# A change to a kernel

A Trainium2 kernel in raw Bass. Each change is traced through the code before it is run; then its result is given, and at the end why.

## The inputs

From the reference program:

~~~python
D_MODEL = 2048
BATCH = 1
SEQ = 256
DEPTH = 1
HEAD_DIM = 128
N_HEADS_FOX = 8
N_HEADS_DIL = 8
DIL_PATTERNS = ((128, 1), (512, 4), (2048, 16))
Q_BLOCK = 128
D_FF = 5632
CONV_WIDTH = 3
EPS = 1e-6
NEG_INF = -1e30
W_FOX = N_HEADS_FOX * HEAD_DIM
W_DIL = N_HEADS_DIL * HEAD_DIM
IN_SPLITS = (W_FOX, W_FOX, W_FOX, N_HEADS_FOX, W_DIL, W_DIL, W_DIL, D_MODEL, D_MODEL)
IN_COLS = sum(IN_SPLITS)
kernel_name = "hybrid_fox_dilated_convffn"
_drawn_inputs = setup_inputs
def setup_inputs(seed: int = 0) -> dict:
    key = jax.random.key(seed)
    ks = jax.random.split(key, 20)
    f32 = jnp.float32
    def nrm(k, shape, scale):
        return jax.random.normal(k, shape, f32) * scale
    return {
        "x": jax.random.normal(ks[0], (BATCH, SEQ, D_MODEL), f32),
        "g_attn": 1.0 + nrm(ks[1], (DEPTH, D_MODEL), 0.02),
        "w_in": nrm(ks[2], (DEPTH, D_MODEL, IN_COLS), D_MODEL ** -0.5),
        "b_forget": 3.0 + nrm(ks[3], (DEPTH, N_HEADS_FOX), 0.5),
        "g_q_fox": 1.0 + nrm(ks[4], (DEPTH, N_HEADS_FOX, HEAD_DIM), 0.02),
        "g_k_fox": 1.0 + nrm(ks[5], (DEPTH, N_HEADS_FOX, HEAD_DIM), 0.02),
        "g_q_dil": 1.0 + nrm(ks[6], (DEPTH, N_HEADS_DIL, HEAD_DIM), 0.02),
        "g_k_dil": 1.0 + nrm(ks[7], (DEPTH, N_HEADS_DIL, HEAD_DIM), 0.02),
        "w_br_fox": nrm(ks[8], (DEPTH, W_FOX, D_MODEL), W_FOX ** -0.5),
        "w_br_dil": nrm(ks[9], (DEPTH, W_DIL, D_MODEL), W_DIL ** -0.5),
        "w_out": nrm(ks[10], (DEPTH, D_MODEL, D_MODEL), D_MODEL ** -0.5),
        "g_ffn": 1.0 + nrm(ks[11], (DEPTH, D_MODEL), 0.02),
        "w_up": nrm(ks[12], (DEPTH, D_MODEL, 2 * D_FF), D_MODEL ** -0.5),
        "w_conv": nrm(ks[13], (DEPTH, CONV_WIDTH, 2 * D_FF), CONV_WIDTH ** -0.5),
        "b_conv": nrm(ks[14], (DEPTH, 2 * D_FF), 0.02),
        "w_down": nrm(ks[15], (DEPTH, D_FF, D_MODEL), D_FF ** -0.5),
    }
def setup_inputs(seed=0):
    import zlib
    import numpy as np
    out = dict(_drawn_inputs(seed))
    spreads = {}
    factors = {'g_attn': 6.108,
     'g_q_fox': 8.0,
     'g_k_fox': 8.0,
     'g_q_dil': 8.0,
     'g_k_dil': 8.0,
     'g_ffn': 3.962,
     'b_conv': 3.969}
    for name, (base, spread) in spreads.items():
        noise = np.random.default_rng([zlib.crc32(name.encode()), seed]).standard_normal(out[name].shape)
        drawn = base * np.exp(spread * noise) if base else spread * noise
        out[name] = __import__('jax').numpy.asarray(drawn.astype(out[name].dtype))
    for name, factor in factors.items():
        out[name] = (out[name] * factor).astype(out[name].dtype)
    return out
~~~

## The kernel

This version passes the check below. Parts that the changes do not touch are left out, as marked.

~~~python
import numpy as np
from contextlib import ExitStack
import concourse.bass as bass
from concourse import mybir
P = 128
SEQ = 256
RT = SEQ // P
DM = 2048
HD = 128
NHEADS = 16
D_FF = 5632
NB = 512
KU = 2
UNIT = KU * NB
UPR = 8
KT = DM // P
# ... lines 17 to 22 left out
BLOCKS = D_FF // NB
CT = NB // P
RING = 6
QU = 2
HK = KU * QU
GATE_UNIT = 24
PAIRS = 7
QK = 3
PLAIN = UPR - 2 * QU
LATE = 4
STEPS = ("P3", "P1", "P7", "P6", "P5", "P2", "P4")
QX = 2 * QU
# ... lines 35 to 42 left out
def uses_before(i, q):
    return (PAIRS + 1 if q < QU else 0) + i - first_block(q)
def added_before(i, q):
    before = 2 * PAIRS + 2 if q < QU else 0
    return before + sum(1 if fourth_by_transfer(b, q) else 2 for b in range(first_block(q), i))
def by_transfer_before(i, q):
    return sum(fourth_by_transfer(b, q) for b in range(first_block(q), i))
def fourth_by_transfer(i, q):
    return i < FULL or i >= WHOLE and q in (0, QX - 1)
# ... lines 52 to 58 left out
    units = []
# ... lines 60 to 75 left out
OUT_UNIT = BR_UNIT + 4 * UPR
def out_units():
# ... lines 78 to 83 left out
    units = third(0) + product("P3") + third(1) + product("P1") + third(2) + product("P7") + product("P6")
    units += plain(0, 0) + product("P5") + plain(0, 1) + plain(1, 0) + product("P2") + plain(0, 2)
    return units + product("P4") + plain(0, 3) + plain(1, 1, 2, 3) + third(*range(3, UPR))
OUTS = out_units()
# ... lines 88 to 90 left out
FF_UNIT = OUT_UNIT + len(OUTS)
GATE_PARTS = ("P3", "P5", "P6")
# ... lines 93 to 104 left out
        unit = GATES[n - GATE_UNIT]
    elif OUT_UNIT <= n < FF_UNIT:
        unit = OUTS[n - OUT_UNIT]
# ... lines 108 to 125 left out
    return (0, 2) if m % 2 else (1, 3)
HEAD_UNITS = [(0, 0), (1, 0), (0, 1), (1, 1)] + [(R, u) for R in range(3) for u in range(UPR) if u > 1 or R == 2]
HEAD_AT = {unit: n for n, unit in enumerate(HEAD_UNITS)}
# ... lines 129 to 134 stand in the diff
        def down(u):
            block = i - 1 if u < LATE else i - 2
            if block < 0 or (i == BLOCKS - 1 and u == LATE - 1):
                return []
            return [("D", block, u)]
        def product(name, of=i):
            return [("S", of, name, q) for q in range(quarters(of))]
# ... lines 142 to 158 left out
        if i >= WHOLE:
            units += product("P3") + down(4) + product("P1") + product("P7") + down(5) + product("P6") + down(6)
            units += down(7) + product("P5") + down(0) + down(1) + product("P2")
            units += product("P4") + down(2) if i == BLOCKS - 1 else down(2) + product("P4") + down(3)
            continue
        units += product("P3") + some("P1", 0) + down(4) + some("P1", 1, 2) + some("P7", 0, 1) + down(5)
        units += some("P7", 2)
        units += product("P6") + down(6) + product("P5") + down(7) + plain(1, 0, 1) + down(0) + down(1)
# ... lines 167 to 178 stand in the diff
SHIFTED = (14, 15)
def seeded(i):
    return 0 <= i < BLOCKS - 2
def seeds_before(i, c):
# ... lines 183 to 188 stand in the diff
    before = raw_use(FF_UNIT - 1)[1] if slot_of(k) < RAW_SLOTS else 0
    return before + sum(slot_of(m) == slot_of(k) for m in range(k + 1))
LAST_OWN = ("P5", "P6", "P3", "P1")
LAST_STEPS = ("P3", "P1", "P6", "P5", "P7")
LAST_AT = {name: len(STEPS) + n + 1 for n, name in enumerate(LAST_STEPS)}
PART_AT = {name: n + 1 for n, name in enumerate(STEPS)}
# ... lines 195 to 198 left out
S_GATT = S_ID + P
S_GFFN = S_GATT + KT
# ... lines 201 to 203 left out
S_WC = S_SEL + 8
# ... lines 205 to 215 left out
def decoder_layer(nc, x, x_t, smalls, consts, w_in, w_fox, w_dil, w_out, w_up, w_down, decay_dram, out):
# ... lines 217 to 224 left out
    out_rows = out.rearrange("b (r p) n -> p (b r) n", p=P)
# ... lines 226 to 228 left out
    with ctx:
        def sb(name, shape, dt=f32):
            return ctx.enter_context(nc.sbuf_tensor(name, shape, dt))
        def sem(name):
            return ctx.enter_context(nc.semaphore(name))
# ... lines 234 to 236 left out
        w_hi = sb("w_hi", [P, RING, KU, NB], f32r)
        w_lo = sb("w_lo", [P, RING, KU, NB], f32r)
# ... lines 239 to 245 left out
        work = sb("work", [P, 8192])
        odd = sb("odd", [P, 3072])
        tmp = sb("tmp", [P, RT, NB])
# ... lines 249 to 252 left out
        wf = sb("wf", [P, 2 * SEQ], f32r)
        st = sb("st", [P, 96])
        acc = ctx.enter_context(nc.psum_tensor("acc", [P, 8, 512], f32))
        bank = [acc[:, i, :] for i in range(8)]
# ... lines 257 to 263 left out
        xr = work[:, 4096:8192].rearrange("p (r n) -> p r n", r=RT)
# ... lines 265 to 280 left out
        silu = work[:, 1024:2048].rearrange("p (j s) -> p j s", j=CT)
# ... lines 282 to 294 left out
        def gate_part(name, kt, parts):
            if name in GATE_PARTS:
                part = parts[:, GATE_PARTS.index(name), kt, :]
                return part[:, 0:P], part[:, P:2 * P]
            if name in ("P1", "P7"):
                part = own[:, ("P1", "P7").index(name), kt, :]
# ... lines 301 to 318 left out
        own_more = own_parts[:, :].rearrange("p (b k s) -> p b k s", b=4, s=2 * P)
        def last_of(name, k):
            if name in LAST_OWN:
                part = own_more[:, LAST_OWN.index(name), k, :]
                return part[:, 0:P], part[:, P:2 * P]
            kt, r = {"P7": (12, 1), "P2": (14, 0), "P4": (14, 1)}[name]
            return actB[:, kt + k, r * P:r * P + P], actB[:, kt + k, SEQ + r * P:SEQ + r * P + P]
        def last_half(name, half):
# ... lines 327 to 332 stand in the diff
            return odd[:, m * HK * P:(m + 1) * HK * P].rearrange("p (k s) -> p k s", k=HK)
        decay_all = work[:, 4096:6144].rearrange("p (h s) -> p h s", s=SEQ)
        decay = work[0:8, 3072:3072 + SEQ]
        key_squares = work[:, 7168:8192].rearrange("p (r n) -> p r n", r=RT)
        key_rows = work[:, 3072:4096].rearrange("p (r n) -> p r n", r=RT)
        def rows_of_heads(nth):
            return key_rows if nth % 2 and nth > 1 else tmp
# ... lines 340 to 365 left out
        x_at = [raw_x[:, q, :] for q in range(QU)] + [raw_at[6], raw_at[4]]
# ... lines 367 to 381 left out
        smalls_in, consts_in, wf_in, x_again, out_done = (
# ... lines 383 to 387 left out
        x_loaded = [sem(f"x_loaded{q}") for q in range(QX)]
        y_loaded = [sem(f"y_loaded{q}") for q in range(QX)]
        x_summed = [sem(f"x_summed{q}") for q in range(QX)]
        y_summed = [sem(f"y_summed{q}") for q in range(QX)]
        hi_done, lo_done, used = sem("hi_done"), sem("lo_done"), sem("unit_used")
# ... lines 393 to 411 left out
        y_added = [sem(f"y_added{q}") for q in range(QX)]
        p1_copied, v_copied, u0_copied, u1_copied = sem("p1_copied"), sem("v_copied"), sem("u0_copied"), sem("u1_copied")
        c11_done, c12_done, c21_done, c22_done = sem("c11_done"), sem("c12_done"), sem("c21_done"), sem("c22_done")
        gate_ready, val_ready, tap2, conv_done, silu_done = (
            sem("gate_ready"), sem("val_ready"), sem("tap2"), sem("conv_done"), sem("silu_done"))
        up_scaled = sem("up_scaled")
        h_made, h_part_hi, h_part_lo = sem("h_made"), sem("h_part_hi"), sem("h_part_lo")
        g_p1, g_v, g_u0, g_u1 = sem("g_p1"), sem("g_v"), sem("g_u0"), sem("g_u1")
        g_c11, g_c12, g_c21, g_c22 = sem("g_c11"), sem("g_c12"), sem("g_c21"), sem("g_c22")
        g_v7, g_sig, kept_hi, kept_lo = (
            sem("g_v7"), sem("g_sig"), sem("kept_hi"), sem("kept_lo"))
        a_ready, a_hi, a_lo, d_added = sem("a_ready"), sem("a_hi"), sem("a_lo"), sem("d_added")
        d_seeded = sem("d_seeded")
        row_max, den_ready, rden_ready, dil_merged, tap1, ss_ready, fa_sum, fa_neg = (
            sem("row_max"), sem("den_ready"), sem("rden_ready"), sem("dil_merged"), sem("tap1"),
# ... lines 427 to 433 stand in the diff
        @block.sync
        def _(sp):
            def load(R, u, col):
# ... lines 437 to 439 left out
                elif n > RAW_SLOTS:
                    sp.wait_ge(lo_done, n - RAW_SLOTS)
# ... lines 442 to 444 left out
            def load_late(n, src):
                if n >= BR_UNIT + RAW_SLOTS:
                    sp.wait_ge(lo_done, n - RAW_SLOTS)
                s = raw_use(n)[0]
                sp.dma_start(raw[:, s, :].rearrange("p (k n) -> p k n", k=KU), src).then_inc(w_loaded[s], 16)
# ... lines 450 to 468 left out
            def load_gate_b11(c, q):
                to = raw_x[:, q, :].rearrange("p (k n) -> p k n", k=KU)
                sp.dma_start(to, pair_tile(0, c, q)).then_inc(x_loaded[q], 16)
            def load_gate_b21(c, q):
                to = raw_x[:, q, :].rearrange("p (k n) -> p k n", k=KU)
                sp.dma_start(to, pair_tile(0, c, QU + q)).then_inc(x_loaded[q], 16)
# ... lines 475 to 479 left out
            def load_b11(i, q):
                sp.dma_start(x_at[q], up_tile(0, i, first_pair(q))).then_inc(x_loaded[q], 16)
            def load_b21(i, q):
                sp.dma_start(x_at[q], up_tile(0, i, second_pair(q))).then_inc(x_loaded[q], 16)
            def load_b22(i, q):
                sp.dma_start(y_at[q], up_tile(1, i, second_pair(q))).then_inc(y_loaded[q], 16)
            def load_unit(unit):
                s = slot_of(LOAD_AT[unit])
                to = raw_at[s]
                if unit[0] == "U":
# ... lines 490 to 495 stand in the diff
                    to = to.rearrange("p (k n) -> p k n", k=KU)
                sp.dma_start(to, src).then_inc(w_loaded[s], 16)
            for u in range(UPR):
# ... lines 499 to 513 left out
            sp.dma_start(xr[:, 0, :], x_rows[:, 0, :]).then_inc(x_in[0], 16)
            for u in range(2, UPR):
                load(1, u, 1024)
                if u == 3:
                    sp.dma_start(xr[:, 1, :], x_rows[:, 1, :]).then_inc(x_in[1], 16)
# ... lines 519 to 558 left out
            def load_out(k):
                unit = OUT_LOADS[k]
                if unit[0] == "G":
                    _, c, side, j = unit
                    src = pair_tile(side, c, 2 * QU + j)
                else:
                    src = pair_tile(2, PAIRS, unit[1])
                s = raw_use(OUT_AT[unit])[0]
                sp.dma_start(raw[:, s, :].rearrange("p (k n) -> p k n", k=KU), src).then_inc(w_loaded[s], 16)
            for k in range(RAW_SLOTS):
                sp.wait_ge(lo_done, OUT_UNIT - RAW_SLOTS + k)
                load_out(k)
            for n, unit in enumerate(OUTS, OUT_UNIT):
                if unit[0] != "H":
                    k = OUT_LOAD_AT[unit] + RAW_SLOTS
                    if k < len(OUT_LOADS):
                        sp.wait_ge(lo_done, n)
# ... lines 576 to 578 left out
                if name == "P5":
                    sp.wait_ge(lo_done, n)
                    load_gate_b21(c, q)
                elif name == "P2":
                    sp.wait_ge(y_added[q], 2 * c + 2)
                    load_b11(0, q)
                elif name == "P4":
                    sp.wait_ge(lo_done, n)
                    load_b22(0, q)
            sp.wait_ge(o_lo, NHEADS)
            for k in range(2):
                load_unit(LOADS[k])
# ... lines 591 to 597 stand in the diff
                        sp.wait_ge(lo_done, n)
                        load_unit(LOADS[k])
                    continue
                _, i, name, q = unit
                if unit == ("S", 1, "P6", 0):
                    sp.wait_ge(lo_done, n)
                    for k in SHIFTED:
                        load_unit(LOADS[next_in_slot(k)])
                if name == "P5":
                    sp.wait_ge(lo_done, n)
                    load_b21(i, q)
                elif name == "P2" and i + 1 < BLOCKS:
                    if fourth_by_transfer(i, q):
                        sp.wait_ge(lo_done, n)
                    else:
                        sp.wait_ge(y_added[q], added_before(i, q) + 2)
                    load_b11(i + 1, q)
                    if i == FULL - 1 and q == QU - 1:
                        sp.wait_ge(part_lo, len(STEPS))
                        load_b11(FULL, QU)
# ... lines 618 to 623 stand in the diff
                    if i == FULL - 1 and q == QU - 1:
                        sp.wait_ge(more_lo, len(STEPS))
                        load_b22(FULL, QU)
# ... lines 627 to 641 stand in the diff
                    for k, kt in enumerate(kts):
                        a_h = act[:, kt, r * P:(r + 1) * P]
                        a_l = act[:, kt, SEQ + r * P:SEQ + (r + 1) * P]
                        o = banks[r][:, :]
                        nc.tensor.matmul(o, lhsT=a_h, rhs=w_hi[:, s, k, :], start=first and k == 0, stop=False,
                                         skip_group_check=onto_seed)
                        nc.tensor.matmul(o, lhsT=a_h, rhs=w_lo[:, s, k, :], start=False, stop=False,
# ... lines 649 to 656 stand in the diff
                s = n % RING
                for r in rows:
                    o = (o0, o1)[r]
                    if r == 1 and u0_wait:
                        pe.wait_ge(u0_copied, u0_wait)
                    for k, kt in enumerate(kts):
                        a_h = act[:, kt, r * P:(r + 1) * P]
                        a_l = act[:, kt, SEQ + r * P:SEQ + (r + 1) * P]
                        nc.tensor.matmul(o, lhsT=a_h, rhs=w_hi[:, s, k, :], start=False, stop=False,
                                         skip_group_check=True)
                        nc.tensor.matmul(o, lhsT=a_h, rhs=w_lo[:, s, k, :], start=False, stop=False,
                                         skip_group_check=True)
                        mm = nc.tensor.matmul(o, lhsT=a_l, rhs=w_hi[:, s, k, :], start=False,
                                              stop=kt == KT - 1, skip_group_check=True)
                if 1 in rows:
                    mm.then_inc(used, 1)
            def product_unit(n, name, q, o, first, last):
                pe.wait_ge(lo_done, n)
                s = n % RING
                for k in range(KU):
                    if q == QX - 1:
                        a_h, a_l = last_of(name, k)
                    else:
                        part = part_of(name)[:, KU * q + k, :] if q < QU else more_of(name)[:, k, :]
                        a_h, a_l = part[:, 0:P], part[:, P:2 * P]
                    nc.tensor.matmul(o, lhsT=a_h, rhs=w_hi[:, s, k, :], start=first and k == 0, stop=False,
                                     skip_group_check=True)
                    nc.tensor.matmul(o, lhsT=a_h, rhs=w_lo[:, s, k, :], start=False, stop=False,
                                     skip_group_check=True)
                    mm = nc.tensor.matmul(o, lhsT=a_l, rhs=w_hi[:, s, k, :], start=False, stop=last and k == KU - 1,
                                          skip_group_check=True)
# ... lines 688 to 1016 left out
            def product(n, i, name, q):
                if q == 0:
# ... lines 1019 to 1028 left out
                    elif name == "P6":
                        pe.wait_ge(p1_copied, i + 1)
                    elif name == "P5":
                        pe.wait_ge(v_copied, i + 1)
                    elif name == "P2":
                        pe.wait_ge(p1_copied, i + 1)
# ... lines 1035 to 1042 left out
                o = bank[{"P3": 1, "P1": 0, "P7": 3, "P6": 0, "P5": 0, "P2": 2, "P4": 3}[name]][:, :]
                product_unit(n, name, q, o, q == 0 and name in ("P3", "P1", "P7"), q == quarters(i) - 1)
            def plain_up(n, i, side, j, rows=(0, 1)):
                if i == 0 and side == 1 and j % 2 == 0:
                    pe.wait_ge(plain_lo, j // 2 + 1)
                kt = KU * (2 * quarters(i) + j)
                o0, o1 = (bank[1], bank[0]) if side else (bank[2], bank[3])
                act = actA if kt < 3 * CT else actB
# ... lines 1051 to 1057 stand in the diff
                if u == 0:
                    pe.wait_ge(a_lo, i + 1)
                if u % 2 == 0:
                    if i == BLOCKS - 2 and c == 2:
                        pe.wait_ge(c12_done, BLOCKS)
# ... lines 1063 to 1081 stand in the diff
                        turn_val(BLOCKS - 1)
                    elif unit[2] == LATE and unit[1] < BLOCKS - 2:
                        turn_val(unit[1] + 1)
                    continue
                if unit[0] == "U":
# ... lines 1087 to 1112 left out
        def _(act):
            def high(n):
                if n >= UNITS:
                    return
                if pair_product(n):
                    _, c, name, q = pair_product(n)
                    src = raw_x[:, q, :] if name in ("P1", "P5", "P2") else raw_y[:, q, :]
                    if name == "P1":
                        act.wait_ge(x_loaded[q], 16 * (2 * c + 1))
                    elif name == "P5":
                        act.wait_ge(x_summed[q], 16 * (c + 1))
                    elif name == "P2":
                        act.wait_ge(x_loaded[q], 16 * (2 * c + 2))
# ... lines 1126 to 1129 left out
                    elif name == "P6":
                        act.wait_ge(y_added[q], 2 * c + 1)
                    else:
                        act.wait_ge(y_added[q], 2 * c + 2)
                elif n < FF_UNIT:
# ... lines 1135 to 1144 stand in the diff
                    blocks = uses_before(i, q)
                    y_sums = blocks + by_transfer_before(i, q)
                    if name == "P1":
                        act.wait_ge(x_loaded[q], 16 * (2 * blocks + 1))
                    elif name == "P5":
                        act.wait_ge(x_summed[q], 16 * (blocks + 1))
                    elif name == "P2":
                        act.wait_ge(x_loaded[q], 16 * (2 * blocks + 2))
# ... lines 1153 to 1156 left out
                    elif name == "P6":
                        act.wait_ge(y_added[q], added_before(i, q) + 1)
                    elif not fourth_by_transfer(i, q):
                        act.wait_ge(y_added[q], added_before(i, q) + 2)
                    else:
                        act.wait_ge(y_summed[q], 16 * (y_sums + 2))
                if n >= RING:
                    act.wait_ge(used, n - RING + 1)
# ... lines 1165 to 1294 left out
            for slot in range(3 * UPR):
# ... lines 1296 to 1302 left out
                if slot in (8, 15, 23):
                    R = (8, 15, 23).index(slot)
# ... lines 1305 to 1532 left out
            def running_sum(n, unit):
# ... lines 1534 to 1554 left out
                elif unit == ("S", i, "P2", QX - 1) and i >= WHOLE:
                    act.wait_ge(used, n + 1)
                    act.wait_ge(val_ready, i)
                    nc.scalar.activation(val[0], bank[2][:, :], ACT.Copy, scale=xrs2[:, 0:1]).then_inc(c11_done, 1)
                elif unit == ("U", i, 0, plain_units(i) - 1):
# ... lines 1560 to 1562 left out
                    nc.scalar.activation(val[0], bank[2][:, :], ACT.Copy, scale=xrs2[:, 0:1]).then_inc(c11_done, 1)
                elif unit == ("U", i, 1, plain_units(i) - 1):
# ... lines 1565 to 1567 left out
                    nc.scalar.activation(gate[1], bank[0][:, :], ACT.Copy, scale=xrs2[:, 1:2]).then_inc(u1_copied, 1)
            def seed_down(i, c):
# ... lines 1570 to 1572 left out
                else:
                    act.wait_ge(d_added, 8 * i + 2 * c)
                nc.scalar.activation(acc[:, 5:7, :], xr[:, :, c * NB:(c + 1) * NB], ACT.Copy).then_inc(d_seeded, 1)
            def down_out(n, unit):
                kind, i = unit[0], unit[1]
                if kind != "D" or unit[2] % 2 == 0:
                    return
                c = unit[2] // 2
                if seeded(i):
                    act.wait_ge(used, n + 1)
                    nc.scalar.activation(xr[:, :, c * NB:(c + 1) * NB], acc[:, 5:7, :], ACT.Copy).then_inc(d_added, RT)
# ... lines 1584 to 1592 stand in the diff
                    x2t_copy(3, bank[4:6])
                    plain_high(3)
                elif unit == ("S", 1, "P7", 1):
                    newest_tap(0, 1)
                elif unit == ("S", 1, "P5", QU - 1):
                    hidden_high(0)
                if unit == ("S", 1, "P6", 1):
                    high(n - 1 + RING)
                if unit != ("S", 1, "P6", 0):
                    high(n + RING)
                if unit == ("S", 0, "P5", QU - 1):
                    x2_squares(3)
# ... lines 1605 to 1610 stand in the diff
                    elif unit == ("D", BLOCKS - 2, LATE):
                        hidden_high(BLOCKS - 1)
                    elif unit[2] == 6 and unit[1] < BLOCKS - 2:
# ... lines 1614 to 1616 left out
                    elif unit == ("D", FULL - 1, 3):
# ... lines 1618 to 1664 left out
        def _(dve):
            def low(n):
                if n >= UNITS:
                    return
                pair = pair_product(n)
                if pair:
                    _, c, name, q = pair
# ... lines 1672 to 1691 stand in the diff
                dve.wait_ge(scores, h + 1)
                parts = ((0, P), (P, 3 * P))
                if dil:
                    nc.vector.tensor_tensor(prob[:, :], bank[4][:, 0:3 * P], bias[:, :], ALU.add).then_inc(biased, 1)
                    dve.wait_ge(biased, h - 7)
                for i, (a, b) in enumerate(parts):
                    if dil:
                        t = nc.vector.reduce_max(mx[:, i:i + 1], prob[:, a:b], AX.X)
                    else:
                        t = nc.vector.tensor_tensor_reduce(out=prob[:, a:b], in0=bank[4][:, a:b], in1=bias[:, a:b],
                                                           scale=1.0, scalar=-3.0e38, op0=ALU.add, op1=ALU.max,
# ... lines 1703 to 1705 left out
                nc.vector.tensor_scalar(nmx, mx, -1.0, None, ALU.mult).then_inc(maxed, 1)
                dve.wait_ge(exped, h + 1)
                if dil:
                    for i, (a, b) in enumerate(parts):
                        t = nc.vector.tensor_tensor_reduce(out=prob[:, a:b], in0=prob[:, a:b], in1=count[:, a:b],
                                                           scale=1.0, scalar=0.0, op0=ALU.mult, op1=ALU.add,
# ... lines 1712 to 1731 left out
            def scaled_low(dst_src, kt, bank_half, gains, done):
                dst, src = dst_src
# ... lines 1734 to 1736 left out
            def part_low(name):
                dve.wait_ge(part_hi, PART_AT[name])
                hi, lo, part = part_of(name)[:, :, 0:P].bitcast(f32), part_of(name)[:, :, P:2 * P], fp32_part[name]
# ... lines 1740 to 2088 left out
            def x2_norm():
                dve.wait_ge(x2_sq, 8)
                nc.vector.tensor_reduce(out=xss, in_=ssp.rearrange("p (r c) -> p r c", r=RT), axis=AX.X,
                                        op=ALU.add).then_inc(sums_x, 1)
                dve.wait_ge(sums_x, 3)
                nc.vector.tensor_scalar(xms, xss, 1.0 / DM, EPS, ALU.mult, ALU.add).then_inc(ms_x, 1)
            def older_tap(i, side, tap):
# ... lines 2096 to 2107 left out
                t.then_inc(tap1 if tap else conv_done, 1)
            def hidden(i):
                dve.wait_ge(silu_done, i + 1)
                dve.wait_ge(conv_done, 2 * i + 2)
                nc.vector.tensor_tensor(silu, conv, silu, ALU.mult).then_inc(a_ready, 1)
            def hidden_low(i):
                dve.wait_ge(a_hi, i + 1)
                nc.vector.tensor_tensor(hidden_of(i)[:, :, SEQ:2 * SEQ], silu, hidden_of(i)[:, :, 0:SEQ].bitcast(f32),
# ... lines 2116 to 2132 stand in the diff
                nc.vector.scalar_tensor_tensor(out=part, in0=o, scalar=scale, in1=part, op0=ALU.mult, op1=ALU.add)\
                    .then_inc(done, 1)
            def empty_banks(n, unit):
                kind, i = unit[0], unit[1]
                if kind == "D" and unit[2] % 2 == 1:
                    if not seeded(i):
                        add_down(n, i, unit[2] // 2)
                    if unit[2] == 1 and FULL <= i + 1 < BLOCKS:
                        dve.wait_ge(u1_copied, i + 2)
                        result(bank[3][:, :], nrs2[:, 1:2], gate[1], c22_done)
                elif unit == ("D", i, 0) and WHOLE <= i + 1 < BLOCKS:
                    dve.wait_ge(u0_copied, i + 2)
                    result(bank[1][:, :], xrs2[:, 0:1], gate[0], c12_done)
                elif unit == ("S", i, "P4", QX - 1) and i >= WHOLE:
                    dve.wait_ge(used, n + 1)
                    dve.wait_ge(v_copied, i + 1)
                    result(bank[3][:, :], xrs2[:, 1:2], val[1], c21_done)
                elif unit == ("D", i, 0) and 0 < i + 1 < FULL:
                    dve.wait_ge(u1_copied, i + 2)
                    result(bank[3][:, :], nrs2[:, 1:2], gate[1], c22_done)
                elif unit == ("U", i, 1, plain_units(i) - 1):
                    dve.wait_ge(used, n + 1)
                    dve.wait_ge(u0_copied, i + 1)
                    dve.wait_ge(up_scaled, 1)
                    result(bank[1][:, :], xrs2[:, 0:1], gate[0], c12_done)
                    if i == 0:
                        dve.wait_ge(u1_copied, 1)
                        dve.wait_ge(nrs_ready, 1)
                        result(bank[3][:, :], nrs2[:, 1:2], gate[1], c22_done)
                elif unit == ("U", 0, 0, 2) or unit == ("U", i, 0, plain_units(i) - 1) and i:
                    dve.wait_ge(used, AT["U", i, 0, plain_units(i) - 1] + 1)
                    dve.wait_ge(v_copied, i + 1)
                    dve.wait_ge(up_scaled, 2)
# ... lines 2166 to 2178 stand in the diff
                        older_tap(BLOCKS - 1, 1, 1)
                        older_tap(BLOCKS - 1, 1, 0)
                        hidden(BLOCKS - 1)
                    elif i == BLOCKS - 2 and u == LATE:
# ... lines 2183 to 2240 left out
        def _(pool):
# ... lines 2242 to 2310 left out
            def add_tile(side, i, kt_pair, to, done):
                nc.gpsimd.dma_start(to, w_up[1 - side, i, kt_pair, :, :], accum_op=ALU.add).then_inc(done, 16)
            for n, unit in enumerate(FFN, FF_UNIT):
# ... lines 2314 to 2316 left out
                if name == "P3":
                    pool.wait_ge(lo_done, n)
                    add_tile(1, i, first_pair(q), y_at[q], y_summed[q])
                elif name == "P7":
                    pool.wait_ge(y_added[q], added_before(i, q) + 1)
                    add_tile(1, i, first_pair(q), x_at[q], x_summed[q])
                elif name == "P6" and fourth_by_transfer(i, q):
                    pool.wait_ge(lo_done, n)
                    add_tile(0, i, second_pair(q), y_at[q], y_summed[q])
# ... lines 2326 to 2331 stand in the diff
    c[:, C_U:C_U + P] = i <= s
    c[:, C_M:C_M + P] = 1.0
    for n, d in enumerate((i - s, i - s + P, i - s)):
        at = slice(n * P, (n + 1) * P)
# ... lines 2336 to 2340 left out
def kernel(x, g_attn, w_in, b_forget, g_q_fox, g_k_fox, g_q_dil, g_k_dil, w_br_fox, w_br_dil, w_out, g_ffn,
# ... lines 2342 to 2344 left out
    def tiles(v):
# ... lines 2346 to 2359 left out
    up = np.ascontiguousarray(np.asarray(w_up)[0].reshape(UPR, KU, P, 2, BLOCKS, NB).transpose(3, 4, 0, 2, 1, 5))
    up = up.reshape(2, BLOCKS, UPR, P, UNIT)
# ... lines 2362 to 2374 left out
~~~

## The check

Each version is built for the chip and then run in the instruction-level simulator with its race detector on. The run must end, and the outputs must be finite and agree with the reference within bounds. A version can fail by a data race, a semaphore race, a deadlock, NaN or inf, wrong values, a read of memory that it has not written, or a refusal by the build. The simulator fills memory that was never written with NaN and refuses most reads of bytes that still belong to an earlier tile.

## Change 1, to the kernel above

~~~diff
--- before.py
+++ after.py
@@ -129,6 +129,13 @@
 ROUND_BANKS = ((2, 3), (0, 1), (2, 3))
 PAIR_LOADS_AT = {14: (1, 0), 17: (1, 1), 20: (0, 0), 23: (0, 1)}
 OUT_BANKS = {"P3": 3, "P1": 0, "P7": 2, "P6": 0, "P5": 0, "P2": 1, "P4": 2}
+TAIL_STEPS = ("P1", "P7", "P6", "P5", "P2", "P4", "P3")
+TAIL_BANKS = {"P1": 4, "P6": 4, "P5": 4, "P7": 7, "P4": 7, "P2": 2, "P3": 5}
+TAIL_TILE = {"P1": 4, "P2": 5, "P3": 7}
+TAIL_SUMS = {"P4": (0, (7, 6, 4, 5)), "P6": (1, (7, 6, 4)), "P7": (2, (7, 6)), "P5": (3, (4, 6))}
+TAIL_PARTS = ("P1", "P7", "P6", "P5", "P3")
+TAIL_MADE = {"P5": 13, "P6": 14, "P7": 15, "P3": 16}
+TAIL_STORES = ((0, 0), (1, 0), (0, 1), (1, 1), (1, 3), (0, 2), (1, 2), (0, 3))
 def ffn_units():
     units = []
     for i in range(BLOCKS):
@@ -167,12 +174,13 @@
         units += some("P2", 0, 1) + some("P4", 0, 1) + some("P2", 2) + some("P4", 2)
         units += plain(0, 0) + down(2) + plain(0, 1) + down(3)
     units += [("D", BLOCKS - 2, u) for u in range(LATE - 1, UPR)]
-    units += [("D", BLOCKS - 1, u) for u in range(UPR)]
+    units += [("D", BLOCKS - 1, u) for u in range(LATE)]
+    units += [("T", BLOCKS - 1, name) for name in TAIL_STEPS]
     return units
 FFN = ffn_units()
 AT = {unit: FF_UNIT + m for m, unit in enumerate(FFN)}
 UNITS = FF_UNIT + len(FFN)
-LOADS = [unit for unit in FFN if unit[0] != "S"]
+LOADS = [unit for unit in FFN if unit[0] in ("U", "D", "O") or unit[0] == "T" and unit[2] in TAIL_TILE]
 LOAD_AT = {unit: m for m, unit in enumerate(LOADS)}
 FIRST_SLOTS = (8, 9, 0, 1, 2, 3)
 SLOTS = 10
@@ -183,6 +191,10 @@
     return 4 * i + c
 def slot_of(k):
     return FIRST_SLOTS[k % len(FIRST_SLOTS)]
+def tail_sum_loads(q):
+    return 2 * uses_before(BLOCKS, q) + 1
+def tail_sum_adds(q):
+    return uses_before(BLOCKS, q) + next(len(tiles) - 1 for at, tiles in TAIL_SUMS.values() if at == q)
 def next_in_slot(k):
     return next((m for m in range(k + 1, len(LOADS)) if slot_of(m) == slot_of(k)), len(LOADS))
 def load_count(k):
@@ -327,6 +339,15 @@
             if name in LAST_OWN:
                 return own_more[:, LAST_OWN.index(name), :, half * P:half * P + P]
             return actB[:, 12:14, half * SEQ + P:half * SEQ + 2 * P]
+        def tail_part(name):
+            if name == "P7":
+                return wf[:, :].rearrange("p (k s) -> p k s", k=KU)
+            return own_more[:, LAST_OWN.index(name), :, :]
+        t11, t21 = silu[:, 0:2, 0:P], silu[:, 0:2, P:SEQ]
+        t12, t22 = silu[:, 2:4, 0:P], silu[:, 2:4, P:SEQ]
+        def tail_sum(m):
+            return work[:, m * KU * P:(m + 1) * KU * P].rearrange("p (k s) -> p k s", k=KU)
+        fp32_tail = {"P1": t11, "P5": tail_sum(0), "P6": tail_sum(1), "P7": tail_sum(2), "P3": tail_sum(3)}
         def hidden_of(i):
             return actA[:, 2 * CT:3 * CT, :] if i % 2 else actA[:, 3 * CT:4 * CT, :]
         def sum_at(m):
@@ -427,7 +448,7 @@
             sem("ss_ready"), sem("fa_sum"), sem("fa_neg"))
         decay_rows = [sem(f"decay_rows{m}") for m in range(4)]
         decay_summed, decay_out, decay_kept = sem("decay_summed"), sem("decay_out"), sem("decay_kept")
-        biased, slope_now, warm, row0_done = sem("biased"), sem("slope_now"), sem("warm"), sem("row0_done")
+        biased, slope_now, warm = sem("biased"), sem("slope_now"), sem("warm")
         block = ctx.enter_context(nc.Block())
         def prepared(h):
             return 2 * (h + 1) if h < 8 else 16 + h - 7
@@ -490,6 +511,8 @@
                     src = up_tile(unit[2], unit[1], 2 * quarters(unit[1]) + unit[3])
                 elif unit[0] == "D":
                     src = w_down[unit[1], unit[2], :, :]
+                elif unit[0] == "T":
+                    src = w_down[unit[1], TAIL_TILE[unit[2]], :, :]
                 else:
                     _, c, u = unit
                     src = w_out_v[:, KU * u:KU * u + KU, NB * c:NB * c + NB]
@@ -591,7 +614,12 @@
             for k in range(RAW_SLOTS):
                 sp.wait_ge(lo_done, FF_UNIT - RAW_SLOTS + k)
                 load_unit(LOADS[2 + k])
+            def load_tail_base(q):
+                base = next(tiles[0] for at, tiles in TAIL_SUMS.values() if at == q)
+                sp.dma_start(x_at[q], w_down[BLOCKS - 1, base, :, :]).then_inc(x_loaded[q], 16)
             for n, unit in enumerate(FFN, FF_UNIT):
+                if unit[0] == "T" and unit[2] not in TAIL_TILE:
+                    continue
                 if unit[0] != "S":
                     k = next_in_slot(LOAD_AT[unit])
                     if k < len(LOADS) and LOAD_AT[unit] not in SHIFTED:
@@ -618,6 +646,12 @@
                     elif i == WHOLE - 1 and q == QX - 2:
                         sp.wait_ge(more_lo, LAST_AT["P5"])
                         load_b11(WHOLE, QX - 1)
+                elif name == "P2":
+                    if fourth_by_transfer(i, q):
+                        sp.wait_ge(lo_done, n)
+                    else:
+                        sp.wait_ge(y_added[q], added_before(i, q) + 2)
+                    load_tail_base(q)
                 elif name == "P4" and i + 1 < BLOCKS:
                     sp.wait_ge(lo_done, n)
                     load_b22(i + 1, q)
@@ -627,15 +661,14 @@
                     elif i == WHOLE - 1 and q == QX - 2:
                         sp.wait_ge(more_lo, LAST_AT["P5"])
                         load_b22(WHOLE, QX - 1)
-            for c in range(4):
-                for r in range(RT):
-                    sp.wait_ge(d_added, 8 * (BLOCKS - 1) + 2 * c + r + 1)
-                    sp.dma_start(out_rows[:, r, c * NB:(c + 1) * NB], xr[:, r, c * NB:(c + 1) * NB])\
-                        .then_inc(out_done, 16)
+            for m, (r, c) in enumerate(TAIL_STORES):
+                sp.wait_ge(d_added, 8 * (BLOCKS - 1) + m + 1)
+                sp.dma_start(out_rows[:, r, c * NB:(c + 1) * NB], xr[:, r, c * NB:(c + 1) * NB])\
+                    .then_inc(out_done, 16)
             sp.wait_ge(out_done, 16 * 4 * RT)
         @block.tensor
         def _(pe):
-            def rows_unit(n, act, kts, banks, first, last, row0=None, onto_seed=False):
+            def rows_unit(n, act, kts, banks, first, last, onto_seed=False):
                 pe.wait_ge(lo_done, n)
                 s = n % RING
                 for r in range(RT):
@@ -649,8 +682,6 @@
                                          skip_group_check=onto_seed)
                         mm = nc.tensor.matmul(o, lhsT=a_l, rhs=w_hi[:, s, k, :], start=False,
                                               stop=last and k == KU - 1, skip_group_check=onto_seed)
-                    if row0 is not None and r == 0:
-                        mm.then_inc(row0, 1)
                 mm.then_inc(used, 1)
             def plain_unit(n, act, kts, o0, o1, u0_wait, rows=(0, 1)):
                 pe.wait_ge(lo_done, n)
@@ -1051,7 +1082,7 @@
                 plain_unit(n, act, (kt, kt + 1), o0[:, :], o1[:, :], i + 1 if side and j == 0 else 0, rows)
             def down_pair(i, c):
                 at = 4 * (i - BLOCKS + 2) + c
-                pairs = {2: (0, 1), 3: (2, 3), 4: (5, 6), 5: (0, 1), 6: (2, 3), 7: (4, 7)}.get(at, (5, 6))
+                pairs = {2: (0, 1), 3: (2, 3), 4: (5, 6), 5: (0, 1)}.get(at, (5, 6))
                 return bank[pairs[0]], bank[pairs[1]]
             def down_unit(n, i, u):
                 c = u // 2
@@ -1063,19 +1094,51 @@
                         pe.wait_ge(u1_copied, BLOCKS)
                     elif i == BLOCKS - 2 and c == 3:
                         pe.wait_ge(c21_done, BLOCKS)
-                    elif i == BLOCKS - 1 and c < 3:
+                    elif i == BLOCKS - 1:
                         pe.wait_ge(d_added, 8 * i - 4 + 2 * c)
-                    elif i == BLOCKS - 1:
-                        pe.wait_ge(conv_done, 2 * BLOCKS)
                     elif seeded(i):
                         pe.wait_ge(d_seeded, seeds_before(i, c) + 1)
                     elif i or c:
                         pe.wait_ge(d_added, 8 * i + 2 * c)
-                last = i == BLOCKS - 1 and u == UPR - 1
                 k = KU * (u % 2)
                 rows_unit(n, hidden_of(i), (k, k + 1), down_pair(i, c), u % 2 == 0 and not seeded(i), u % 2 == 1,
-                          row0_done if last else None, seeded(i))
+                          seeded(i))
+            def tail_product(n, name):
+                if name == "P1":
+                    pe.wait_ge(conv_done, 2 * BLOCKS)
+                elif name == "P6" or name == "P2":
+                    pe.wait_ge(p1_copied, BLOCKS + 1)
+                elif name == "P5":
+                    pe.wait_ge(g_v, PAIRS + 2)
+                elif name == "P4":
+                    pe.wait_ge(g_v7, PAIRS + 2)
+                elif name == "P3":
+                    pe.wait_ge(d_seeded, seeds_before(BLOCKS - 2, 0) + 1)
+                if name in TAIL_PARTS:
+                    pe.wait_ge(h_part_lo, 8 + TAIL_PARTS.index(name) + 1)
+                pe.wait_ge(lo_done, n)
+                o = bank[TAIL_BANKS[name]]
+                s = n % RING
+                for k in range(KU):
+                    if name in TAIL_PARTS:
+                        part = tail_part(name)[:, k, :]
+                        a_h, a_l = part[:, 0:P], part[:, P:2 * P]
+                    else:
+                        kt, at = KU + k, P if name == "P4" else 0
+                        a_h = hidden_of(BLOCKS - 1)[:, kt, at:at + P]
+                        a_l = hidden_of(BLOCKS - 1)[:, kt, SEQ + at:SEQ + at + P]
+                    first = name in ("P1", "P7") and k == 0
+                    nc.tensor.matmul(o, lhsT=a_h, rhs=w_hi[:, s, k, :], start=first, stop=False,
+                                     skip_group_check=True)
+                    nc.tensor.matmul(o, lhsT=a_h, rhs=w_lo[:, s, k, :], start=False, stop=False,
+                                     skip_group_check=True)
+                    mm = nc.tensor.matmul(o, lhsT=a_l, rhs=w_hi[:, s, k, :], start=False, stop=k == KU - 1,
+                                          skip_group_check=True)
+                mm.then_inc(used, 1)
             for n, unit in enumerate(FFN, FF_UNIT):
+                if unit[0] == "T":
+                    tail_product(n, unit[2])
+                    continue
                 if unit[0] == "D":
                     down_unit(n, unit[1], unit[2])
                     if unit == ("D", BLOCKS - 2, LATE - 1):
@@ -1135,10 +1198,14 @@
                     s, loads = raw_use(n)
                     src = raw[:, s, :]
                     act.wait_ge(w_loaded[s], 16 * loads)
-                elif FFN[n - FF_UNIT][0] != "S":
+                elif FFN[n - FF_UNIT] in LOAD_AT:
                     k = LOAD_AT[FFN[n - FF_UNIT]]
                     src = raw_at[slot_of(k)]
                     act.wait_ge(w_loaded[slot_of(k)], 16 * load_count(k))
+                elif FFN[n - FF_UNIT][0] == "T":
+                    q = TAIL_SUMS[FFN[n - FF_UNIT][2]][0]
+                    src = x_at[q]
+                    act.wait_ge(x_summed[q], 16 * tail_sum_adds(q))
                 else:
                     _, i, name, q = FFN[n - FF_UNIT]
                     src = (x_at if name in ("P1", "P5", "P2") else y_at)[q]
@@ -1584,9 +1651,30 @@
                 following = (i, c + 1) if c < 3 else (i + 1, 0)
                 if seeded(following[0]):
                     seed_down(*following)
+            def tail_high(name):
+                if name == "P1":
+                    act.wait_ge(a_ready, BLOCKS)
+                else:
+                    act.wait_ge(h_made, TAIL_MADE[name])
+                nc.scalar.activation(tail_part(name)[:, :, 0:P], fp32_tail[name], ACT.Copy,
+                                     scale=-1.0 if name == "P1" else 1.0).then_inc(h_part_hi, 1)
+            def tail_copy(n, name):
+                act.wait_ge(used, n + 1)
+                if name == "P1":
+                    act.wait_ge(d_added, 8 * (BLOCKS - 1))
+                    nc.scalar.activation(bank[2], bank[4], ACT.Copy, scale=-1.0).then_inc(p1_copied, 1)
+                elif name == "P7":
+                    nc.scalar.activation(tmp[:, 1, :], bank[7], ACT.Copy).then_inc(g_v7, 1)
+                elif name == "P5":
+                    act.wait_ge(d_seeded, seeds_before(BLOCKS - 2, 0) + 1)
+                    nc.scalar.activation(xr[:, 0, 3 * NB:], bank[4], ACT.Copy).then_inc(g_u0, 1)
+                else:
+                    nc.scalar.activation(tmp[:, 0, :], bank[4], ACT.Copy, scale=-1.0).then_inc(g_v, 1)
             for n, unit in enumerate(FFN, FF_UNIT):
                 running_sum(n, unit)
                 down_out(n, unit)
+                if unit[0] == "T" and unit[2] in ("P1", "P7", "P6", "P5"):
+                    tail_copy(n, unit[2])
                 if unit == ("U", 1, 1, 0):
                     seed_down(0, 0)
                 if unit == ("S", 0, "P5", QU - 1):
@@ -1605,6 +1693,14 @@
                 elif unit == ("U", 0, 1, 0):
                     act.wait_ge(warm, 2)
                     nc.scalar.activation(st[:, 91:92], st[:, 90:91], ACT.Silu)
+                if unit == ("D", BLOCKS - 1, 2):
+                    act.wait_ge(d_added, 8 * (BLOCKS - 1) + 2)
+                    nc.scalar.activation(bank[5], xr[:, 0, 3 * NB:], ACT.Copy).then_inc(d_seeded, 1)
+                elif unit == ("D", BLOCKS - 1, 0):
+                    for part in TAIL_PARTS:
+                        tail_high(part)
+                if unit[0] == "T":
+                    continue
                 if unit[0] == "D":
                     if unit == ("D", BLOCKS - 2, LATE - 1):
                         newest_tap(BLOCKS - 1, 1)
@@ -1672,20 +1768,21 @@
                     src = raw_x[:, q, :] if name in ("P1", "P5", "P2") else raw_y[:, q, :]
                 elif n < FF_UNIT:
                     src = raw[:, raw_use(n)[0], :]
-                elif FFN[n - FF_UNIT][0] != "S":
+                elif FFN[n - FF_UNIT] in LOAD_AT:
                     src = raw_at[slot_of(LOAD_AT[FFN[n - FF_UNIT]])]
+                elif FFN[n - FF_UNIT][0] == "T":
+                    src = x_at[TAIL_SUMS[FFN[n - FF_UNIT][2]][0]]
                 else:
                     _, i, name, q = FFN[n - FF_UNIT]
                     src = (x_at if name in ("P1", "P5", "P2") else y_at)[q]
                 dve.wait_ge(hi_done, n)
                 nc.vector.tensor_tensor(w_lo[:, n % RING, :, :], src.rearrange("p (k n) -> p k n", k=KU),
                                         w_hi[:, n % RING, :, :].bitcast(f32), ALU.subtract).then_inc(lo_done, 1)
-                if (pair and name == "P2"
-                        or n >= FF_UNIT and FFN[n - FF_UNIT][2] == "P2" and not fourth_by_transfer(i, q)):
+                up = n >= FF_UNIT and FFN[n - FF_UNIT][0] == "S"
+                if pair and name == "P2" or up and name == "P2" and not fourth_by_transfer(i, q):
                     dve.wait_ge(lo_done, n)
                     nc.vector.tensor_tensor(y_at[q], y_at[q], x_at[q], ALU.add).then_inc(y_added[q], 1)
-                elif (n >= FF_UNIT and FFN[n - FF_UNIT][2] == "P7"
-                      or pair and name == "P7"):
+                elif (pair or up) and name == "P7":
                     dve.wait_ge(lo_done, n)
                     nc.vector.tensor_tensor(y_at[q], y_at[q], x_at[q], ALU.add).then_inc(y_added[q], 1)
             def softmax_head(h, bias, dil):
@@ -2116,17 +2213,11 @@
                                         ALU.subtract).then_inc(a_lo, 1)
             def down_banks(i, c):
                 at = 4 * (i - BLOCKS + 2) + c
-                pairs = {2: (0, 1), 3: (2, 3), 4: (5, 6), 5: (0, 1), 6: (2, 3), 7: (4, 7)}.get(at, (5, 6))
+                pairs = {2: (0, 1), 3: (2, 3), 4: (5, 6), 5: (0, 1)}.get(at, (5, 6))
                 return bank[pairs[0]], bank[pairs[1]]
             def add_down(n, i, c):
-                row0 = i == BLOCKS - 1 and c == 3
-                if row0:
-                    dve.wait_ge(row0_done, 1)
-                else:
-                    dve.wait_ge(used, n + 1)
+                dve.wait_ge(used, n + 1)
                 for r in range(RT):
-                    if row0 and r == 1:
-                        dve.wait_ge(used, n + 1)
                     part = xr[:, r, c * NB:(c + 1) * NB]
                     nc.vector.tensor_tensor(part, down_banks(i, c)[r][:, :], part, ALU.add).then_inc(d_added, 1)
             def result(o, scale, part, done):
@@ -2166,13 +2257,72 @@
                     result(bank[3][:, :], xrs2[:, 1:2], val[1], c21_done)
                 elif unit == ("O", 3, UPR - 1):
                     add_x2(n, 3, bank[6:8])
+            def make_tail():
+                n1, n2, s3, n4 = (fp32_tail[name] for name in ("P5", "P6", "P7", "P3"))
+                dve.wait_ge(a_ready, BLOCKS)
+                nc.vector.tensor_tensor(n1, t21, t22, ALU.subtract).then_inc(h_made, 1)
+                dve.wait_ge(h_made, TAIL_MADE["P5"])
+                nc.vector.tensor_tensor(n2, t11, n1, ALU.subtract).then_inc(h_made, 1)
+                nc.vector.tensor_tensor(s3, t11, t21, ALU.subtract).then_inc(h_made, 1)
+                dve.wait_ge(h_made, TAIL_MADE["P7"])
+                nc.vector.tensor_tensor(n4, t12, n2, ALU.subtract).then_inc(h_made, 1)
+            def tail_low(name):
+                dve.wait_ge(h_part_hi, 12 + TAIL_PARTS.index(name) + 1)
+                part = tail_part(name)
+                hi, lo = part[:, :, 0:P].bitcast(f32), part[:, :, P:2 * P]
+                if name == "P1":
+                    nc.vector.scalar_tensor_tensor(out=lo, in0=fp32_tail[name], scalar=-1.0, in1=hi, op0=ALU.mult,
+                                                   op1=ALU.subtract).then_inc(h_part_lo, 1)
+                else:
+                    nc.vector.tensor_tensor(lo, fp32_tail[name], hi, ALU.subtract).then_inc(h_part_lo, 1)
+            def tail_rows(r, side):
+                return xr[:, r, (2 + side) * NB:(3 + side) * NB]
+            def tail_sums(n, name):
+                if name == "P7":
+                    dve.wait_ge(g_v7, PAIRS + 2)
+                    dve.wait_ge(d_added, 8 * (BLOCKS - 1))
+                    nc.vector.tensor_tensor(tail_rows(1, 1), tail_rows(1, 1), tmp[:, 1, :], ALU.subtract)\
+                        .then_inc(g_u1, 1)
+                elif name == "P6":
+                    dve.wait_ge(g_v, PAIRS + 2)
+                    nc.vector.tensor_tensor(tail_rows(1, 0), tail_rows(1, 0), tmp[:, 0, :], ALU.add).then_inc(g_c21, 1)
+                elif name == "P5":
+                    dve.wait_ge(g_u0, PAIRS + 2)
+                    dve.wait_ge(g_u1, PAIRS + 2)
+                    nc.vector.tensor_tensor(tail_rows(1, 1), bank[4], tail_rows(1, 1), ALU.add).then_inc(d_added, 1)
+                elif name == "P2":
+                    dve.wait_ge(used, n + 1)
+                    nc.vector.tensor_tensor(tail_rows(0, 0), bank[2], tail_rows(0, 0), ALU.add).then_inc(d_added, 1)
+                elif name == "P4":
+                    dve.wait_ge(used, n + 1)
+                    dve.wait_ge(g_c21, PAIRS + 2)
+                    nc.vector.tensor_tensor(tail_rows(1, 0), bank[7], tail_rows(1, 0), ALU.add).then_inc(d_added, 1)
+                elif name == "P3":
+                    dve.wait_ge(used, n + 1)
+                    dve.wait_ge(g_u0, PAIRS + 2)
+                    nc.vector.tensor_tensor(tail_rows(0, 1), bank[5], tail_rows(0, 1), ALU.add).then_inc(d_added, 1)
             for n, unit in enumerate(FFN, FF_UNIT):
-                empty_banks(n, unit)
+                last_adds = unit[0] == "D" and unit[1] == BLOCKS - 1
+                if not last_adds:
+                    empty_banks(n, unit)
                 if unit == ("S", 0, "P5", QU - 1):
                     plain_low(3)
                 elif unit == ("S", 1, "P5", QU - 1):
                     hidden_low(0)
                 low(n + RING)
+                if unit == ("D", BLOCKS - 2, UPR - 1):
+                    make_tail()
+                elif unit == ("D", BLOCKS - 1, 0):
+                    for part in ("P1", "P7", "P6"):
+                        tail_low(part)
+                elif unit == ("D", BLOCKS - 1, 1):
+                    for part in ("P5", "P3"):
+                        tail_low(part)
+                if last_adds:
+                    empty_banks(n, unit)
+                if unit[0] == "T":
+                    tail_sums(n, unit[2])
+                    continue
                 if unit[0] == "D":
                     _, i, u = unit
                     if i == BLOCKS - 2 and u == LATE - 1:
@@ -2326,6 +2476,16 @@
                     if i == 0 and q == QU - 1:
                         pool.wait_ge(ms_x, 2)
                         nc.gpsimd.tensor_tensor(xrs2, xms, mhalf[:, 0:2], ALU.pow).then_inc(rs_x, 1)
+            for more in range(3):
+                for q, tiles in TAIL_SUMS.values():
+                    if more + 1 >= len(tiles):
+                        continue
+                    if more:
+                        pool.wait_ge(x_summed[q], 16 * (uses_before(BLOCKS, q) + more))
+                    else:
+                        pool.wait_ge(x_loaded[q], 16 * tail_sum_loads(q))
+                    nc.gpsimd.dma_start(x_at[q], w_down[BLOCKS - 1, tiles[more + 1], :, :], accum_op=ALU.add)\
+                        .then_inc(x_summed[q], 16)
 def _constants():
     c = np.zeros((P, C_N), np.float32)
     i, s = np.arange(P)[:, None], np.arange(P)[None, :]
~~~

### Trace

1. The hunks, in order.
 - Tables: `TAIL_STEPS`, `TAIL_BANKS` (4, 7, 2, 5), `TAIL_TILE`, `TAIL_SUMS`, `TAIL_MADE`, `TAIL_STORES`.
 - `FFN`: the last block keeps D units 0..3, then seven T units. `LOADS` takes T only for P1, P2, P3.
 - `tail_sum_loads`, `tail_sum_adds`: counts on `x_loaded`, `x_summed`.
 - `tail_part` (`wf`, `own_more`), `t11..t22` (`silu`), `tail_sum` (`work[:, 0:1024]`).
 - `row0_done` goes, with its wait and increment.
 - SP: T loads, `load_tail_base` into `x_at[q]`, new store order.
 - PE: `tail_product`; `down_pair` loses entries 6 and 7.
 - ACT: `high`, `tail_high`, `tail_copy`, a seed of bank 5.
 - DVE: `low`, `make_tail`, `tail_low`, `tail_sums`; the adds of the last D units move after `low`.
 - Pool: accumulating DMAs into `x_at[q]`.

2. Algebra. Let Aij be hidden row tile i, k pair j, and B11, B21, B12, B22 = tiles 4, 5, 6, 7. `n1`=A21-A22, `n2`=A11-n1, `s3`=A11-A21, `n4`=A12-n2.
 Bank 4 after P1 is -A11B11. P6 adds n2(B22+B12+B11) and P5 adds n1(B11+B12). Bank 7 is s3(B22+B12), then plus A22(B22+B12+B11+B21).
 - Output (0,2): bank 2 = -bank 4 = A11B11, plus P2 = A12B21. Correct.
 - Output (1,2): -bank 4 after P6, plus bank 7. A11B11 - n2(B22+B12+B11) + s3(B22+B12) + A22(B22+B12+B11+B21). B11: A11-A11+A21-A22+A22 = A21. B12 and B22: -A11+A21-A22+A11-A21+A22 = 0. But B21 has A22, so the total is A21B11+A22B21. Correct.
 - Output (1,3): bank 4 after P5, minus P7. B11: -A11+n2+n1 = 0. B12: n2+n1-s3 = A21. B22: n2-s3 = A11-A21+A22-A11+A21 = A22. Correct.
 - Output (0,3): bank 4 plus n4·B22. B12: n2+n1 = A11. B22: n2+n4 = A12. Correct.
 All weight sums are plain additions, so `accum_op=ALU.add` suffices, and the signs need no host change.

3. Does the -1 for P1 reach both halves? ACT writes `scale=-1.0`; DVE computes `scalar=-1.0` times t11, then subtracts hi. That is the residue of -t11. P2 and P4 read `hidden_of(BLOCKS - 1)` at kt 2, 3, with `at` 0 and P: A12 and A22. Closed.

4. Accumulation bits. P1 and P7 start banks 4 and 7. P2 runs without start on bank 2, which ACT filled. The Trainium skill (PSUM) states that ACT writes leave the bits alone and an unflagged matmul adds only where they are set. Bank 2 was last written by D of block BLOCKS-2, c=3: `3: (2, 3)`, a full 128×512 output with start, so the bits are set. Bank 5 was last written by D of the last block, c=0, pair (5, 6), also whole. P6, P5 and P4 follow matmuls in their own banks. Every seed is added to.

5. Bank collisions.
 - Bank 4: P1 waits `conv_done, 2 * BLOCKS`, the wait the removed pair (4, 7) used; P7 on bank 7 is behind it. P6 waits `p1_copied`, P5 waits `g_v`. DVE reads bank 4 after `g_u0`, so after ACT's read.
 - Bank 7: P4 waits `g_v7`.
 - Bank 2: ACT waits `d_added, 8 * (BLOCKS - 1)`, so DVE has drained it; P2 waits `p1_copied, BLOCKS + 1`.
 - Bank 5: ACT waits `8 * (BLOCKS - 1) + 2`, both rows of c=0; P3 waits `d_seeded, seeds_before(BLOCKS - 2, 0) + 1`. Seeds number four per seeded block, 4(BLOCKS-2), and `4 * i + c` matches.
 D of the last block, c=0, waits 8(BLOCKS-1)-4, which drains (5, 6); c=1 waits two more, which drains (0, 1). Closed.

6. Weight loads. The end of `LOADS` is D0, D1, D2, D3, P1, P2, P3. With six slots P3 reuses D0's slot, P2 that of D 7 of block BLOCKS-2, P1 that of D 6; each load follows `lo_done, n`. Slots 8, 9, 0..3 do not name raw 4 and 6, which are `x_at[3]` and `x_at[2]`. SP skips the T units without a tile.

7. Summed tiles. For q=0 and 3 of the last block `fourth_by_transfer` holds, so the base load waits `lo_done, n`, the last read of `x_at[q]`. For q=1 and 2 DVE also reads it in `y_at + x_at`, and the load waits `y_added ... + 2`. Earlier loads are two per use, so the base is number 2·uses+1: `tail_sum_loads`. Pool's first add waits for that; later adds wait `16 * (uses_before + more)`, the full count of the add before. The skill's DMA page warns that overlapping accumulates lose writes; here one is in flight per buffer. `high` waits for uses + len-1: three adds for P4, two for P6, one each for P7 and P5. Closed.

8. Could the reordering deadlock? RING is 6: D0 prepares P6, D1 P5, D2 P2, D3 P4, and T P1 prepares P3. ACT calls `high(n + RING)` before the new T `continue`, so P3 is prepared. At T P1, `tail_copy` waits for P1, and `high` needs that same `used` value.
 At D0 ACT does `high(P6)`, then five `tail_high`, whose `h_made` comes from DVE at D(BLOCKS-2, 7). DVE does `low(P6)`, then `tail_low`. At D1 DVE does `low(P5)`, `tail_low`, then the c=0 add; ACT's bank 5 seed comes at D2, after `high(P2)`, which needs D2 done. D2 waits for no c=0 add. No cycle.

9. DVE `low`: T names equal S names, so might T P2 or P7 add into `y_at`? `up` requires kind "S". Closed.

10. Buffers. `make_tail` waits `a_ready, BLOCKS` before writing `work[:, 0:1024]`; silu at 1024:2048 is only read. `n2` waits 13 and `n4` waits 15, so the same-engine results it reads are finished. `own_more` is last read by the last block's products, which feed conv and silu before `a_ready`. `wf` is 512 wide and fits two parts of 256. Later users of `wf` and `tmp` stand in lines left out.

11. Row updates. ACT's write of `xr[:, 0, 3 * NB:]` follows its own seed read through `d_seeded`. DVE's (1,2) second add waits `g_c21`, its (1,3) add waits `g_u1`, its (0,3) add waits `g_u0`. The `d_added` order is four rows of c=0, 1, then P5 (1,3), P2 (0,2), P4 (1,2), P3 (0,3): exactly `TAIL_STORES`. Eight stores make 128.

12. Reused counters. `g_*` expects PAIRS+1 = 8 earlier increments, matching the eight pairs of `uses_before`. `h_made` 12, `h_part_hi` 12 and `h_part_lo` 8 as bases depend on lines left out; the unequal hi and lo bases cannot be checked. A base too low would let the engine that waits (ACT or DVE on `h_made`, DVE on `h_part_hi`, PE on `h_part_lo`) read early, one too high would hang.

13. Weighing. No printed line gives a fault. The riskiest new access is P2 accumulating onto ACT's copy in bank 2, closed by D c=3's full-bank write and by `pe.wait_ge(p1_copied, BLOCKS + 1)`. What remains is the unseen bases of step 12 and unseen uses of `wf` and `tmp`. The forecast is a pass.

Verdict before the run: it passes the check (chance of passing: 80 in 100).

### Result

The version passed the check. It also gave the right result on a Trainium2 chip.

## Why change 1 passed

A near version failed with a data race:

~~~text
PsumBankConflict: PSUM bank conflict (core 0): DVE READ(acc) and the earlier Activation READ(acc) both use PSUM bank 4, partitions 0-31, and nothing orders them: the earlier instruction is Activation instruction #1180 and engine DVE is only synchronized with Activation instructions through #1179.
Prior Instruction I-11016 : ACT Activation wait:S[d_seeded]>=37 out=[dt.float32@work_set+5632:[[8192, 128], [1, 512]]] in=[dt.float32@acc_set+2048:[[4096, 128], [1, 512]], 0, 1, 0] func=ActivationFunctionType.Copy  update:S[g_u0]++1
[cut]
~~~

From that version to this one:

~~~diff
--- before.py
+++ after.py
@@ -2288,5 +2288,5 @@
                     nc.vector.tensor_tensor(tail_rows(1, 0), tail_rows(1, 0), tmp[:, 0, :], ALU.add).then_inc(g_c21, 1)
                 elif name == "P5":
-                    dve.wait_ge(used, n + 1)
+                    dve.wait_ge(g_u0, PAIRS + 2)
                     dve.wait_ge(g_u1, PAIRS + 2)
                     nc.vector.tensor_tensor(tail_rows(1, 1), bank[4], tail_rows(1, 1), ALU.add).then_inc(d_added, 1)
~~~

The easiest break was bank 4 after P5, which two engines read. ACT copies it: `nc.scalar.activation(xr[:, 0, 3 * NB:], bank[4], ACT.Copy).then_inc(g_u0, 1)`. DVE adds it into output (1,3): `tail_rows(1, 1), bank[4], tail_rows(1, 1)`. Both depend on the same matmul, so a wait on `used` orders each behind PE and neither behind the other.

In this version `dve.wait_ge(g_u0, PAIRS + 2)` makes DVE wait for ACT's copy itself.

The near version had `dve.wait_ge(used, n + 1)` there. Its message names exactly this pair: a DVE READ and Activation #1180, which updates `S[g_u0]`, on bank 4, with DVE synchronized only through #1179. The ACT instruction's wait, `S[d_seeded]>=37`, is the bank 5 seed, since 4 × 9 + 1 = 37 with BLOCKS = 11. That seed is an earlier instruction of ACT itself, issued at D unit 2 of the last block, so this wait does not order ACT's copy against DVE's read.

The deciding rule is on the skill's PSUM page and in the message: two engines may not touch one bank and quadrant at once, reads against reads included.

`g_u0` also implies `used`, because `tail_copy` waits `used, n + 1` first, so nothing was lost by replacing the wait.

The trace in hindsight. The forecast was right. Step 5 decided it: "DVE reads bank 4 after `g_u0`, so after ACT's read" is the line the near version lacked, though step 13 ranked bank 2 as riskier.
Step 3's signs and step 8's order hold in the printed code. 
Steps 10 and 12 rested on left-out lines: other users of `wf` and `tmp`, and the bases 12, 12 and 8 of `h_made`, `h_part_hi` and `h_part_lo`. The pass settles that these bases neither hang the run nor leave a race that the detector reports.

To carry over. When two engines read one PSUM bank and quadrant after the same matmul, check that one is ordered behind the other, for example by a wait on the other's completion semaphore; a shared wait on the matmul does not order the two reads.
